# A change to a kernel

A Trainium2 kernel in raw Bass. Each change is traced through the code before it is run; then its result is given, and at the end why.

## The inputs

From the reference program:

~~~python
D_MODEL = 1024
BATCH = 1
SEQ = 1024
DEPTH = 1
DEC_BATCH = 8
DEC_SEQ = 4
PAST_LEN = 1024
PAGE_SIZE = 128
D_MIX = D_MODEL
MLA_HEADS = 8
QK_NOPE_DIM = 64
QK_ROPE_DIM = 32
QK_HEAD_DIM = QK_NOPE_DIM + QK_ROPE_DIM
V_HEAD_DIM = 64
Q_LORA_RANK = 256
KV_LORA_RANK = 128
MLA_WIDTH = MLA_HEADS * V_HEAD_DIM
RET_HEADS = 8
RET_DK = 64
RET_DV = 64
RET_WIDTH = RET_HEADS * RET_DV
RET_CHUNK = 128
ROPE_THETA = 10000.0
QUERY_BLOCK = 128
IN_SIZES = (Q_LORA_RANK, KV_LORA_RANK, QK_ROPE_DIM, RET_HEADS * RET_DK, RET_HEADS * RET_DK, RET_HEADS * RET_DV, RET_WIDTH)
D_IN = sum(IN_SIZES)
PEER_KEYS = 128
PEER_EXPERTS = PEER_KEYS * PEER_KEYS
PEER_HEADS = 8
PEER_QDIM = 256
PEER_TOPK = 16
PEER_BLOCK = 256
EPS = 1e-6
kernel_name = "hymba_mla_retnet_peer_step"
_drawn_inputs = setup_inputs
def setup_inputs(seed: int = 0) -> dict:
    key = jax.random.key(seed)
    ks = jax.random.split(key, 24)
    n_pages = PAST_LEN // PAGE_SIZE
    n_used = DEC_BATCH * n_pages
    n_pool = n_used + n_used // 4
    def nrm(k, shape, scale):
        return jax.random.normal(k, shape, jnp.float32) * scale
    def gain(k, shape):
        return 1.0 + 0.02 * jax.random.normal(k, shape, jnp.float32)
    page_table = jax.random.permutation(ks[0], n_pool)[:n_used].reshape(DEC_BATCH, n_pages).astype(jnp.int32)
    return {
        'x_prompt': nrm(ks[1], (BATCH, SEQ, D_MODEL), 1.0),
        'x_sample': nrm(ks[2], (DEC_BATCH, DEC_SEQ, D_MODEL), 1.0),
        'cache_kv_latent': nrm(ks[3], (DEPTH, n_pool, PAGE_SIZE, KV_LORA_RANK), 1.0),
        'cache_k_rope': nrm(ks[4], (DEPTH, n_pool, PAGE_SIZE, QK_ROPE_DIM), 1.0),
        'state_ret': nrm(ks[5], (DEPTH, DEC_BATCH, RET_HEADS, RET_DK, RET_DV), 0.5),
        'page_table': page_table,
        'attn_norm_w': gain(ks[6], (DEPTH, D_MODEL)),
        'w_in': nrm(ks[7], (DEPTH, D_MODEL, D_IN), D_MODEL ** -0.5),
        'q_a_norm_w': gain(ks[8], (DEPTH, Q_LORA_RANK)),
        'w_uq': nrm(ks[9], (DEPTH, Q_LORA_RANK, MLA_HEADS * QK_HEAD_DIM), Q_LORA_RANK ** -0.5),
        'q_norm_w': gain(ks[10], (DEPTH, QK_HEAD_DIM)),
        'kv_a_norm_w': gain(ks[11], (DEPTH, KV_LORA_RANK)),
        'w_ukv': nrm(ks[12], (DEPTH, KV_LORA_RANK, MLA_HEADS * (QK_NOPE_DIM + V_HEAD_DIM)), KV_LORA_RANK ** -0.5),
        'k_norm_w': gain(ks[13], (DEPTH, QK_HEAD_DIM)),
        'ret_norm_w': gain(ks[14], (DEPTH, RET_WIDTH)),
        'w_o': nrm(ks[15], (DEPTH, D_MIX, D_MODEL), D_MIX ** -0.5),
        'ffn_norm_w': gain(ks[16], (DEPTH, D_MODEL)),
        'w_peer_q': nrm(ks[17], (DEPTH, D_MODEL, PEER_HEADS * PEER_QDIM), D_MODEL ** -0.5),
        'peer_sub_keys1': nrm(ks[18], (DEPTH, PEER_KEYS, PEER_QDIM // 2), (PEER_QDIM // 2) ** -0.5),
        'peer_sub_keys2': nrm(ks[19], (DEPTH, PEER_KEYS, PEER_QDIM // 2), (PEER_QDIM // 2) ** -0.5),
        'peer_u': nrm(ks[20], (DEPTH, PEER_EXPERTS, D_MODEL), D_MODEL ** -0.5),
        'peer_v': nrm(ks[21], (DEPTH, PEER_EXPERTS, D_MODEL), 0.3),
    }
def setup_inputs(seed=0):
    import zlib
    import numpy as np
    out = dict(_drawn_inputs(seed))
    spreads = {}
    factors = {'q_a_norm_w': 8.0,
     'q_norm_w': 7.205,
     'k_norm_w': 8.0,
     'ret_norm_w': 3.692,
     'ffn_norm_w': 2.708}
    for name, (base, spread) in spreads.items():
        noise = np.random.default_rng([zlib.crc32(name.encode()), seed]).standard_normal(out[name].shape)
        drawn = base * np.exp(spread * noise) if base else spread * noise
        out[name] = __import__('jax').numpy.asarray(drawn.astype(out[name].dtype))
    for name, factor in factors.items():
        out[name] = (out[name] * factor).astype(out[name].dtype)
    return out
~~~

## The kernel

This version passes the check below. Parts that the changes do not touch are left out, as marked.

~~~python
from contextlib import ExitStack
import concourse.bass as bass
from concourse import mybir
ALU = mybir.AluOpType
ACT = mybir.ActivationFunctionType
F32 = mybir.dt.float32
I32 = mybir.dt.int32
U32 = mybir.dt.uint32
AX_X = mybir.AxisListType.X
P = 128
D = 1024
DC = D // P
TILES = 8
ST = 32
SEQS, STEPS = 8, 4
PAGES = 8
H = 8
NOPE, ROPE = 64, 32
QK = NOPE + ROPE
QR, KVR = 256, 128
LAT = QR + KVR + ROPE
K = 16
SLOTS = H * K
GROUPS, GS = 4, 32
U_RING, V_RING = 8, 9
PIECE = 256
N_IN, N_LAT, N_O, N_PQ = 10, 2, 4, 8
O_0 = N_IN + N_LAT
# ... lines 29 to 31 left out
B_TILES = (2, 3)
# ... lines 33 to 35 left out
SCALE = QK ** -0.5
LOWEST = -3.0e38
class Steps:
    def __init__(self, eng, sem):
        self.eng, self.sem, self.n, self.last = eng, sem, 0, None
    def done(self, instruction):
        instruction.then_inc(self.sem, 1)
        self.n += 1
        self.last = (self.sem, self.n)
    def raises(self, instruction, sem, value):
        instruction.then_inc(sem, 1)
        self.last = (sem, value)
    def wait(self, behind=0):
        if self.last is None:
            return
        sem, value = self.last
        if behind:
            assert sem is self.sem
            if value > behind:
                self.eng.wait_ge(sem, value - behind)
# ... lines 56 to 85 left out
def in_order(t):
    return S_TILE + 1 if t == TILES else t + (t > S_TILE)
# ... lines 88 to 113 left out
def wide_no(t, j):
    return WIDE_NO[t, j]
def square_no(t, j):
    return SQUARE_NO[t, j]
def over(ap, axis, shape):
    return ap.unsqueeze(axis).to_broadcast(shape)
# ... lines 120 to 126 stand in the diff
                        R_sample):
    with ExitStack() as ctx:
        mix_rows = nc.dram_tensor("mix_rows", (ST, D), F32).ap()
        pair_rows = nc.dram_tensor("pair_rows", (P, D), F32).ap()
        def sb(name, shape, dt=F32):
            return ctx.enter_context(nc.sbuf_tensor(name, shape, dt))
        def sem(name):
            return ctx.enter_context(nc.semaphore(name))
        ps = ctx.enter_context(nc.psum_tensor("ps", [P, 8, 512], F32))
        acc = ps[:, 0:2, :]
        def bank(i, n=P, w=512):
            return ps[0:n, 2 + i, 0:w]
        ident = sb("ident", [P, P])
        attn_wc = sb("attn_wc", [P, DC])
        qa_wc = sb("qa_wc", [P, 2])
        q_wb = sb("q_wb", [P, QK])
        k_wb = sb("k_wb", [P, QK])
        kva_wb = sb("kva_wb", [P, KVR])
# ... lines 145 to 158 stand in the diff
        ss = sb("ss", [P, 4])
        lat = sb("lat", [P, LAT])
        latn = sb("latn", [P, QR + KVR])
        latT = sb("latT", [P, 3, P])
        kT = sb("kT", [P, H, D])
        vN = sb("vN", [P, TILES, 512])
        qT = sb("qT", [P, H, P])
        rq = qT[:, 0:4, :].rearrange("p h q -> p (h q)")
        rk = qT[:, 4:8, :].rearrange("p h q -> p (h q)")
        rv = sb("rv", [P, 512])
        th = sb("th", [P, 512])
        R = sb("R", [P, 4, 64])
        root_x = sb("root_x", [P, 16])
        root_y = sb("root_y", [P, 16])
        root_t = sb("root_t", [P, 16])
        ms8 = sb("ms8", [P, 16])
        mx = sb("mx", [P, H])
# ... lines 176 to 185 left out
        place_p = sb("place_p", [P, P])
        place_s = sb("place_s", [ST, P])
        spread = sb("spread", [ST, P])
# ... lines 189 to 197 left out
        kd = arena[:, 3328:3840]
        sqk = xT[:, :, :].rearrange("p c q -> p (c q)")[:, 0:512]
        inT = xT
        inT_s = arena[:, 0:1024].rearrange("p (h i) -> p h i", h=H)
        osq = sqk
        oret = mix[:, 512:1024]
        rqT = mix[:, 0:512].rearrange("p (r q) -> p r q", r=4)
        rkT = mix[:, 512:1024].rearrange("p (r q) -> p r q", r=4)
        scores = arena[:, 0:2048].rearrange("p (b k) -> p b k", b=2)
# ... lines 207 to 216 left out
        codesT = sb("codesT", [P, 2, SLOTS], U32)
        coefT = sb("coefT", [P, 2, GS])
        Z = sb("Z", [P, GS * GS])
        h_cur = sb("h_cur", [P, D])
# ... lines 221 to 229 stand in the diff
                return wbuf[:, b].rearrange("p c n -> p (c n)")
            ring = (u_ring, v_ring)[(b - 2) // 4]
            at = 2 * ((b - 2) % 4)
            return ring[:, at:at + 2, :].rearrange("p a d -> p (a d)")
# ... lines 234 to 255 left out
        BATCH = 4
        spare_k = kT[:, :, 512:1024]
        spare_v = vN[:, 4:8, :].rearrange("p t c -> p (t c)")
        def of_s(t, one, other):
            return one if t == TILES else other
# ... lines 261 to 305 left out
        prob = arena[:, 1152:2180]
        pT = arena[:, 2304:3456]
# ... lines 308 to 314 stand in the diff
            return spare_k[:, 2 * (b % BATCH) + j // 4, (j % 4) * KVR:(j % 4 + 1) * KVR]
        first_in = sem("first_in")
        const_in = sem("const_in")
        const_set = sem("const_set")
        tile_in = sem("tile_in")
# ... lines 320 to 322 left out
        vec = sem("vector_steps")
        act_s = sem("scalar_steps")
        squares = sem("squares")
        wide_ready = sem("wide_ready")
# ... lines 327 to 330 left out
        lat_stored = sem("lat_stored")
        latT_ps = sem("latT_ps")
        latT_ready = sem("latT_ready")
        th_ready = sem("th_ready")
        rg_ready = sem("rg_ready")
# ... lines 336 to 343 stand in the diff
        kT_ps = sem("kT_ps")
        qT_ready = sem("qT_ready")
        kT_ready = sem("kT_ready")
        rT_ps = sem("rT_ps")
# ... lines 348 to 354 stand in the diff
        scores_ps = sem("scores_ps")
        scores_ready = sem("scores_ready")
# ... lines 357 to 369 left out
        h_moved = sem("h_moved")
# ... lines 371 to 373 left out
        gelu_done = sem("gelu_done")
        coefT_done = sem("coefT_done")
# ... lines 376 to 430 left out
        sT_ready = sem("sT_ready")
# ... lines 432 to 436 left out
        s_pT_b = sem("s_pT_b")
        s_o_ps = sem("s_o_ps")
# ... lines 439 to 445 stand in the diff
        OUT = [4, 4, 4, 2, 2, 2]
# ... lines 447 to 455 left out
        PEER = [[2, 2], [2, 2], [2, 1], [2, 2], [2, 2], [1, 2], [2, 2], [1, 2], [2, 2]]
        TURN_OVER = 4
        def sites():
            bounds = []
            for t in range(TILES + 1):
                at = (t - 1) * SLOTS + sum(sum(two) for two in PEER[TURN_OVER:])
# ... lines 462 to 471 left out
        class Pace:
            def __init__(self, stretch):
                self.stretch, self.bounds, self.step, self.at = stretch, sites(), 0, 0
            def __call__(self):
                upto = self.bounds[self.step]
# ... lines 477 to 482 left out
        def group_no(t, g):
            return GROUPS * t + g
        block = ctx.enter_context(nc.Block())
        @block.sync
        def _(sp):
            def load_tile(t):
                if t:
                    sp.wait_ge(h_moved, t)
                    sp.wait_ge(wide_ready, wide_no(t - 1, 2))
                if t == TILES:
                    sp.dma_start(resid[0:ST], x_sample).then_inc(tile_in, 16)
                    sp.wait_ge(s_mix_out, 16 * 2)
                    sp.dma_start(mix[0:ST], mix_rows).then_inc(s_mix_in, 16)
# ... lines 496 to 502 stand in the diff
                    return
                loaded.add((t, w))
                b, _, held = PIECE_HOME[t, w]
                if held:
                    sp.wait_ge(piece_done, PIECE_AT[held] + 1)
                n = {N_IN: 2 * 768, N_IN + 1: 2 * 512}.get(w, DC * PIECE)
                sp.dma_start(piece_of(t, w)[:, 0:n], weights[w][:, 0:n]).then_inc(w_in_buf[b], 16)
            def store_latents(t, latent, pe, n):
# ... lines 511 to 519 stand in the diff
                    if t in HOSTS and w in (6, 8):
# ... lines 521 to 523 left out
                if t == 0:
                    for w in range(O_0, O_0 + 8):
                        load_piece(0, w)
                if t in GUESTS:
                    load_pair(t)
# ... lines 529 to 553 stand in the diff
                for w in range(O_0 + 2, PQ_0 + 2):
                    load_piece(t, w)
# ... lines 556 to 564 left out
            def load_guest(g):
                sp.wait_ge(dot_done, (g - 2) * SLOTS)
# ... lines 567 to 570 left out
            def load_pair(t):
                sp.wait_ge(piece_done, PIECE_AT[t - 1, PIECES - 1] + 1)
                sp.wait_ge(pair_out, 32 * (GUESTS.index(t) + 1))
# ... lines 574 to 614 left out
            def load_pages_tables(i):
                sp.wait_ge(scores_ready, H * B_TILES[i] + 5)
                sp.dma_start(rpages, rope_pages).then_inc(s_pages_in, 16)
                sp.wait_ge(lat_stored, 32 * (S_TILE + 2))
# ... lines 619 to 621 left out
            def store_states():
# ... lines 623 to 627 left out
                sp.dma_start(mix_rows[:, 512:1024], th[0:ST]).then_inc(s_mix_out, 16)
            load_tile(0)
            for dst, src in ((ident, eye), (attn_wc, attn_w)):
                sp.dma_start(dst[:], src).then_inc(first_in, 16)
            for w in range(2):
# ... lines 633 to 641 stand in the diff
            for w in range(O_0, PIECES):
                load_piece(TILES, w)
                if w == O_0 + 3:
                    store_y(TILES - 2)
            sp.dma_start(R_prompt.rearrange("(r h) k v -> (h k) r v", h=2), R[:]).then_inc(R_stored, 16)
# ... lines 647 to 649 left out
            sp.wait_ge(lat_stored, 32 * (TILES + 1))
# ... lines 651 to 655 left out
        def _(pool):
            pool.iota(iota16[:], [[1, K]], channel_multiplier=0, allow_small_or_imprecise_dtypes=True).then_inc(const_set, 1)
            pool.memset(Z[:], 0.0).then_inc(const_set, 1)
            def u_rows(t, k):
                i = t * SLOTS + k
                if i == 0:
                    pool.wait_ge(first_codes, 1)
                    pool.wait_ge(piece_done, PIECE_AT[0, O_0 + 3] + 1)
                elif i == K:
                    pool.wait_ge(handed, 1)
                elif k % GS == 0:
                    pool.wait_ge(handed, group_no(t, k // GS) + 1)
# ... lines 668 to 673 left out
            def v_rows(t, g, j):
                v = t * SLOTS + g * GS + j
                if v == 0:
                    pool.wait_ge(piece_done, PIECE_AT[0, O_0 + 7] + 1)
                if v >= V_RING:
                    pool.wait_ge(v_done, v - V_RING + 1)
                at = g * GS + (j if t == TILES else (j % 4) * 8 + j // 4)
# ... lines 681 to 697 left out
        def _(pe):
# ... lines 699 to 706 left out
            def v_round(t, g, r):
                if g == 0 and r == 0:
                    set_acc(t)
                if r == 0:
                    pe.wait_ge(Z_ready, group_no(t, g) + 1)
                last = r >= 14 and g == (0 if t == TILES else GROUPS - 1)
                for half in range(2):
                    for j in range(2 * r, 2 * r + 2):
                        c = j % 4
                        v = t * SLOTS + g * GS + j
                        at = (j if t == TILES else 8 * c + j // 4) * GS
# ... lines 718 to 723 left out
            def turn(t, j, src, n):
                if t == TILES and j == 1:
                    pe.wait_ge(s_mix_in, 16)
                else:
                    pe.wait_ge(wide_ready, wide_no(t, j))
# ... lines 729 to 750 left out
            def turn_guest(t):
                pe.wait_ge(g_x_ready, HOSTS.index(t) + 1)
# ... lines 753 to 755 left out
            def guest_piece(t, w):
                if w == 0:
                    pe.wait_ge(g_xT_b, HOSTS.index(t) + 1)
# ... lines 759 to 778 left out
            def project_all(t, n, slots):
# ... lines 780 to 785 left out
                for w in range(N_IN):
# ... lines 787 to 790 left out
                    if t in HOSTS and w == 0:
                        pe.wait_ge(g_xT_a, HOSTS.index(t) + 1)
# ... lines 793 to 813 left out
            def latents(t, n):
                pe.wait_ge(lat_ready, in_order(t) + 1)
# ... lines 816 to 825 left out
            def queries(t, n):
# ... lines 827 to 830 left out
                pe.wait_ge(latT_ready, in_order(t) + 1)
# ... lines 832 to 837 left out
                mm.then_inc(piece_done, 1)
# ... lines 839 to 845 stand in the diff
                for h in range(H):
# ... lines 847 to 853 stand in the diff
            def retention_inner(t, n):
                pe.wait_ge(rT_ready, in_order(t) + 1)
                rqT_, rkT_ = of_s(t, (rqT_s, rkT_s), (rqT, rkT))
                for h in range(H):
                    a = 64 * (h % 2)
                    mm = pe.matmul(ps[0:n, 2 + (0, 5)[h % 2], (h // 2) * P:(h // 2) * P + n],
                                   rkT_[a:a + 64, h // 2, 0:n], rqT_[a:a + 64, h // 2, 0:n], start=True, stop=True)
                mm.then_inc(inner_ps, 1)
# ... lines 862 to 869 stand in the diff
                weights_landed(t, N_IN + 1)
                pe.wait_ge(rotated, in_order(t) + 1)
                uk, uv = ukv_of(t)
                pe.matmul(bank(3), latT[:, 2, :], uk, start=True, stop=True)
                mm = pe.matmul(bank(4), latT[:, 2, :], uv, start=True, stop=True)
# ... lines 875 to 880 stand in the diff
                retention_inner(t, P)
# ... lines 882 to 899 stand in the diff
            def attention(t, s):
                if s < H:
                    if s == 0:
                        pe.wait_ge(o_taken, in_order(t) + 1)
                        pe.wait_ge(qT_ready, t + 1)
                        pe.wait_ge(kT_ready, t + 1)
                    else:
# ... lines 907 to 913 stand in the diff
                    if s >= 2:
# ... lines 915 to 1015 left out
            def batch_softmax(i, slots):
                pe.wait_ge(sT_ready, i + 1)
# ... lines 1018 to 1020 left out
                pe.transpose(ps[:, 5, 304:304 + STEPS], sT[0:STEPS, PAGES].rearrange("p b c -> p (b c)"),
                             ident[0:STEPS, 0:STEPS]).then_inc(s_ps, 1)
# ... lines 1023 to 1026 left out
                pe.transpose(ps[0:STEPS, 5, 0:P], prob[:, 1024:1028], ident[:]).then_inc(s_pT_ps, 1)
# ... lines 1028 to 1040 left out
                pe.transpose(ps[:, 5, 2 * P:3 * P], ol[:, :], ident[:]).then_inc(s_oT_ps, 1)
            def sample_batch(i, slots):
# ... lines 1043 to 1045 left out
                pe.wait_ge(wide_ready, wide_no(t, 1))
# ... lines 1047 to 1064 left out
            def sample_mixer(slots):
                t, n = TILES, ST
                pe.wait_ge(wide_ready, wide_no(S_TILE, 1))
# ... lines 1068 to 1072 left out
                pe.wait_ge(rg_ready, in_order(t) + 1)
# ... lines 1074 to 1078 left out
                pe.transpose(ps[0:64, 4, 0:32], kp2n[0:n, :], ident[0:n, 0:n]).then_inc(s_q_ps, 1)
# ... lines 1080 to 1104 left out
                for h in range(H):
# ... lines 1106 to 1109 left out
                    if h == 0:
                        pe.wait_ge(inner_ready, in_order(t) + 1)
# ... lines 1112 to 1115 left out
                pe.wait_ge(o_taken, in_order(t) + 1)
# ... lines 1117 to 1143 left out
        def _(act):
            own = Steps(act, act_s)
# ... lines 1146 to 1152 stand in the diff
                    act.wait_ge(Zs_set, 1)
                elif group_no(t, g) >= 1:
                    act.wait_ge(v_done, group_no(t, g) * GS)
# ... lines 1156 to 1164 left out
            def put_y(t):
                act.wait_ge(v_done, min((t + 1) * SLOTS, TILES * SLOTS + GS))
# ... lines 1167 to 1190 left out
            def square_sum(src, n, width, at, wide=junk):
                own.wait()
                out = wide if width == D else junk_lat
                return act.activation(out[0:n, 0:width], src, ACT.Square, accum_out=ss[0:n, at:at + 1])
            def norm_in(t, n):
# ... lines 1196 to 1202 stand in the diff
            def norm_guest(g):
                act.wait_ge(g_x_in, 16 * (GUESTS.index(g) + 1))
# ... lines 1205 to 1207 left out
            def guest_turned(t):
                act.wait_ge(g_turned, HOSTS.index(t) + 1)
# ... lines 1210 to 1215 left out
            def take_guest_pieces(t, i):
# ... lines 1217 to 1221 left out
                elif i < 4:
                    if i == 3:
                        act.wait_ge(pair_out, 32 * HOSTS.index(t) + 32)
# ... lines 1225 to 1228 left out
            def lat_squares(t, n):
# ... lines 1230 to 1233 left out
                if t:
                    act.wait_ge(lat_stored, 32 * in_order(t))
# ... lines 1236 to 1272 left out
            def qkv(t):
                own.done(q_squares(t, P))
                if t in B_TILES:
                    act.wait_ge(kv_ps, B_TILES.index(t) + 1)
# ... lines 1277 to 1289 left out
            def retention(t, n, banks):
                act.wait_ge(rT_ps, in_order(t) + 1)
                own.wait()
                rqT_, rkT_ = of_s(t, (rqT_s, rkT_s), (rqT, rkT))
                if t == TILES:
# ... lines 1295 to 1301 stand in the diff
                    w = (t + 1) * P
                    own.raises(act.activation(scores[:, s % 2, 0:w], scores[:, s % 2, 0:w], ACT.Exp, bias=nb[:, s:s + 1],
                                              scale=SCALE, accum_out=sums[:, s:s + 1]), prob_ready, H * t + s + 1)
# ... lines 1305 to 1437 left out
            def batch_softmax(i, slots):
# ... lines 1439 to 1447 left out
                act.wait_ge(y_stored, 16 * (B_TILES[i] - 1))
                own.raises(act.activation(pT[:, 0:512], ps[:, 6, :], ACT.Copy), s_pT_a, i + 1)
                slots()
            def sample_batch(i, slots):
                first, end = BATCH * i, BATCH * (i + 1)
                act.wait_ge(y_stored, 16 * (B_TILES[i] - 1))
                if B_TILES[i] in HOSTS:
                    act.wait_ge(pair_out, 32 * (HOSTS.index(B_TILES[i]) + 1))
# ... lines 1456 to 1501 left out
        def _(dve):
            own = Steps(dve, vec)
            def do(instruction_of, *args, behind=0, **kwargs):
                own.wait(behind)
                own.done(instruction_of(*args, **kwargs))
            def do_signal(sem_, value, instruction_of, *args, behind=0, **kwargs):
                own.wait(behind)
                own.raises(instruction_of(*args, **kwargs), sem_, value)
# ... lines 1510 to 1517 left out
            def make_coefs(t, g):
                at = slice(g * GS, (g + 1) * GS)
# ... lines 1520 to 1527 stand in the diff
                u = u_ring[:, i % U_RING, :]
                dve.tensor_tensor_reduce(u, u, xn[:, t % 2], 1.0, 0.0, ALU.mult, ALU.add,
                                         dots[:, k:k + 1]).then_inc(dot_done, 1)
# ... lines 1531 to 1537 left out
            def hand_numbers(t, g):
                if t >= 2 and g == 0:
                    dve.wait_ge(v_done, SLOTS * (t - 1))
                at = slice(g * GS, (g + 1) * GS)
                do_signal(handed, group_no(t, g) + 1, dve.transpose, codesT[:, t % 2, at], codes[:, t % 2, at])
            def hand_sample():
# ... lines 1544 to 1550 left out
                dve.wait_ge(v_done, SLOTS * (t - 1))
# ... lines 1552 to 1559 left out
            def norm_in(t, n):
                dve.wait_ge(squares, square_no(t, 1))
                at = of_s(t, 1, 0)
# ... lines 1563 to 1573 left out
            def rotate(dst, src, cos, sin, tmp, shape, signal=None):
                half = shape[-1] // 2
# ... lines 1576 to 1582 left out
            def heads(ap, d=64):
                return ap.rearrange("p (h d) -> p h d", d=d)
            def half(ap, a):
                return ap.rearrange("p (r a) d -> p a r d", a=2)[:, a]
            def rotate_retention(t, n, w, b, dst, signal=None):
                if t in GUESTS:
                    dve.wait_ge(pair_in, 16 * (GUESTS.index(t) + 1))
# ... lines 1590 to 1598 left out
            def latents(t, n):
# ... lines 1600 to 1603 left out
                if t:
                    dve.wait_ge(lat_stored, 32 * in_order(t))
# ... lines 1606 to 1608 left out
            def latents_turned(t, n):
                dve.wait_ge(latT_ps, in_order(t) + 1)
# ... lines 1611 to 1624 left out
            def rotated_key(dst, n):
                rows = rope_s if n == ST else rope_t
                do(dve.tensor_tensor, kpw[0:n], lat[0:n, QR + KVR:], k_wb[0:n, NOPE:], ALU.mult)
                rotate(dst.unsqueeze(1), kpw[0:n].unsqueeze(1), rows[0:n, 0:32].unsqueeze(1),
# ... lines 1629 to 1634 stand in the diff
                do(dve.tensor_reduce, ms8[:, 8:16], heads(sqk), AX_X, ALU.add)
                do(dve.tensor_scalar, ms8[:, 8:16], ms8[:, 8:16], ss[:, 3:4], None, ALU.add)
                do(dve.tensor_scalar, root_x[:, 0:16], ms8[:], 1.0 / QK, EPS, ALU.mult, ALU.add)
# ... lines 1638 to 1662 left out
            def group_root(o):
# ... lines 1664 to 1666 left out
                do(dve.tensor_tensor, heads(o), heads(o), over(root_y[0:n, 0:8], 2, [n, H, 64]), ALU.mult)
            def group_gate(o):
                do(dve.tensor_tensor, o, o, ret_wb[:], ALU.mult)
# ... lines 1670 to 1696 stand in the diff
                    dve.wait_ge(probT_ps, H * t + h + 1)
# ... lines 1698 to 1702 left out
                if s == H + 1:
                    dve.wait_ge(pv_ps, H * (t + 1))
                    do(dve.reciprocal, sums[:], sums[:])
                    do_signal(wide_ready, wide_no(t, 1), dve.tensor_tensor, heads(mix[:, 0:512]), heads(bank(4)),
# ... lines 1707 to 1713 stand in the diff
                dve.wait_ge(piece_done, PIECE_AT[t, O_0 + 3] + 1)
                do_signal(h_ready, t + 1, dve.tensor_tensor, resid[0:n, 512:], resid[0:n, 512:], bank(3, n), ALU.add)
            def norm_ffn(t, n):
# ... lines 1717 to 1727 stand in the diff
                    do(dve.max, values[:, 0:8], src, behind=i)
                for values, indices, src, copy in sets:
                    do(dve.max_index, indices[:, 0:8], values[:, 0:8], src, behind=b)
# ... lines 1731 to 1796 left out
            def project(t, n, slots):
                def head_before(h):
# ... lines 1799 to 1805 stand in the diff
                    dve.wait_ge(g_turned, HOSTS.index(t) + 1)
                    do_signal(g_xT_a, HOSTS.index(t) + 1, dve.tensor_tensor, xT_of(t + 1)[:, 0:4], heads(bank(2), P),
                              over(attn_wc[:, 0:4], 2, [P, 4, P]), ALU.mult)
# ... lines 1809 to 1812 left out
                if t == 0:
                    dve.wait_ge(const_in, 16 * N_CONST)
# ... lines 1815 to 1833 left out
            def gate(t, n):
                dve.wait_ge(th_ready, in_order(t) + 1)
# ... lines 1836 to 1841 left out
            def prompt_front(t, slots):
                project(t, P, slots)
                qkv(t, slots)
                slots()
# ... lines 1846 to 1852 stand in the diff
                slots()
# ... lines 1854 to 1894 left out
            def sample_retention(slots):
                t, n = TILES, ST
                dve.wait_ge(inner_ps, in_order(t) + 1)
# ... lines 1898 to 1928 left out
                dve.wait_ge(o_ps, in_order(t) + 1)
# ... lines 1930 to 1936 left out
            def pages_keys(b):
# ... lines 1938 to 1941 left out
                raw, k3, tmp = (heads(a, ROPE) for a in (raw_rows[b % BATCH], kp, kpt))
# ... lines 1943 to 1946 left out
            def key_sums(b, slots):
                c = b % BATCH
                for j in range(PAGES + 1):
# ... lines 1950 to 1954 left out
                    do_signal(kn_taken, m + 1, dve.tensor_reduce, ss_k[0:n, c, j * 8:(j + 1) * 8], heads(sqn[m % 2][0:n, :]), AX_X, ALU.add)
                pages = ss_k[:, c, 0:64].rearrange("p (j h) -> p j h", j=PAGES)
# ... lines 1957 to 1962 stand in the diff
                ry = root_s[1].rearrange("p (b c) -> p b c", b=BATCH)
# ... lines 1964 to 1969 left out
            def batch_softmax(i, slots):
# ... lines 1971 to 1979 left out
                dve.wait_ge(y_stored, 16 * (B_TILES[i] - 1))
# ... lines 1981 to 2054 left out
def shape_constants():
    import numpy as np
    f = np.float32
    def rope(pos, width):
        half = width // 2
        inv = (f(10000.0) ** (-np.arange(half, dtype=f) / f(half))).astype(f)
        ang = pos.astype(f)[:, None] * inv[None, :]
        c, s = np.cos(ang).astype(f), np.sin(ang).astype(f)
        return np.concatenate([c, c, -s, s], 1)
# ... lines 2064 to 2071 stand in the diff
        i = np.arange(c, dtype=f)
        diff = i[None, :] - i[:, None]
        return np.where(diff[None] >= 0, np.exp(lg[:, None, None] * np.maximum(diff, 0)[None]), 0).astype(f)
# ... lines 2075 to 2080 left out
    within = inner(STEPS)
    s_in = np.zeros((ST, H, ST), f)
    for b in range(SEQS):
# ... lines 2084 to 2091 stand in the diff
        s_same=same, eye=np.eye(P),
        place_rows=np.eye(P)[:, [32 * (i % 4) + i // 4 for i in range(P)]],
        place_new=np.array([[float(i // 32 == n % 4 and i % 32 == n // 4) for i in range(P)] for n in range(ST)]),
        spread_new=np.tile(np.eye(ST), (1, 4)),
    )
    return {k: np.ascontiguousarray(v, dtype=f) for k, v in out.items()}
def kernel(x_prompt, x_sample, cache_kv_latent, cache_k_rope, state_ret, page_table, attn_norm_w, w_in,
# ... lines 2099 to 2117 left out
    ins = dict(
# ... lines 2119 to 2125 left out
        ret_w=np.asarray(ret_norm_w)[0], ffn_w=np.asarray(ffn_norm_w)[0],
# ... lines 2127 to 2145 left out
~~~

## The check

Each version is built for the chip and then run in the instruction-level simulator with its race detector on. The run must end, and the outputs must be finite and agree with the reference within bounds. A version can fail by a data race, a semaphore race, a deadlock, NaN or inf, wrong values, a read of memory that it has not written, or a refusal by the build. The simulator fills memory that was never written with NaN and refuses most reads of bytes that still belong to an earlier tile.

## Change 1, to the kernel above

~~~diff
--- before.py
+++ after.py
@@ -120,7 +120,7 @@
 def hybrid_decoder_step(nc, x_prompt, x_sample, cache_latent, cache_rope, state, page_table,
                         attn_w, weights, qa_w, q_w, kva_w, w_ukT, k_w, ret_w,
                         ffn_w, keys1T, keys2T, up_rows, down_rows,
-                        rope_rows, rope_pages, mask_rows, mask_new, decay_in, decay_cross, decay_k,
+                        rope_rows, rope_pages, causal_rows, mask_new, upto_rows, decay_out, decay_k,
                         decay_state, s_decay_in, s_decay_cross, s_decay_k, s_decay_state, s_same,
                         eye, place_rows, place_new, spread_new,
                         y_prompt, y_sample, lat_prompt, pe_prompt, R_prompt, lat_sample, pe_sample,
@@ -145,14 +145,17 @@
         ret_wb = sb("ret_wb", [P, 512])
         k1T = sb("k1T", [P, P])
         k2T = sb("k2T", [P, P])
-        dec_cross = sb("dec_cross", [P, H])
+        dec_out = sb("dec_out", [P, H])
+        causal = sb("causal", [P, P])
+        upto = sb("upto", [P, P])
+        none = causal[:, 0:1]
         dec_k = sb("dec_k", [P, H])
         dec_state = sb("dec_state", [P, 4])
         iota16 = sb("iota16", [P, K])
         ptab = sb("ptab", [1, SEQS * PAGES], I32)
         resid = sb("resid", [P, D])
         rope_t = sb("rope_t", [P, 192])
-        table = sb("table", [P, D])
+        ffn_wb = sb("ffn_wb", [P, D])
         wbuf = sb("wbuf", [P, 2, DC, PIECE])
         xT = sb("xT", [P, DC, P])
         mix = sb("mix", [P, D])
@@ -221,9 +224,6 @@
         codes = sb("codes", [P, 2, SLOTS], U32)
         gates = sb("gates", [P, 2, SLOTS])
         dots = sb("dots", [P, SLOTS])
-        gelus = sb("gelus", [P, SLOTS])
-        coefs = sb("coefs", [P, SLOTS])
-        dec_in = table[:, :].rearrange("p (h i) -> p h i", h=H)
         def piece_of(t, w):
             b = PIECE_HOME[t, w][0]
             if b < 2:
@@ -308,7 +308,7 @@
         sqn = [pT[:, 0:512], pT[:, 512:1024]]
         ss_k = arena[:, 3456:3744].rearrange("p (b c) -> p b c", b=BATCH)
         kpw8 = arena[:, 3744:4000]
-        root_s = (table[:, 0:288], table[:, 288:576], table[:, 576:864])
+        root_s = (lat[:, 0:288], latn[:, 0:288], th[:, 0:288])
         mla_s = qflat[0:ST, 0:512]
         Zs = kT[:, 0]
         def page(b, j):
@@ -336,8 +336,6 @@
         rotated = sem("rotated")
         kd_ready = sem("kd_ready")
         raw_ready = sem("raw_ready")
-        mask_in = sem("mask_in")
-        ffn_in = sem("ffn_in")
         v_ready = sem("v_ready")
         qk_ready = sem("qk_ready")
         qT_ps = sem("qT_ps")
@@ -348,7 +346,7 @@
         rT_ready = sem("rT_ready")
         inner_ps = sem("inner_ps")
         inner_ready = sem("inner_ready")
-        cross_ps = sem("cross_ps")
+        state_ps = sem("state_ps")
         R_ready = sem("R_ready")
         o_ps = sem("o_ps")
         o_taken = sem("o_taken")
@@ -439,7 +437,7 @@
         s_o = sem("s_o")
         s_oT_ps = sem("s_oT_ps")
         s_oT = sem("s_oT")
-        N_CONST = 14
+        N_CONST = 17
         PROJECT = [3, 3, 4, 4, 3, 3]
         QKV = [3, 2, 3, 3, 2, 2]
         ATTEND = [4] * H + [5, 5]
@@ -496,7 +494,6 @@
                     return
                 sp.dma_start(resid[:], x_prompt[t * P:(t + 1) * P, :]).then_inc(tile_in, 16)
                 sp.dma_start(rope_t[:], rope_rows[t * P:(t + 1) * P, :]).then_inc(tile_in, 16)
-                sp.dma_start(table[:], decay_in).then_inc(tile_in, 16)
             loaded = set()
             def load_piece(t, w):
                 if (t, w) in loaded:
@@ -511,9 +508,6 @@
                 sp.wait_ge(lat_ready, in_order(t) + 1)
                 sp.dma_start(latent, latn[0:n, QR:QR + KVR]).then_inc(lat_stored, 16)
                 sp.dma_start(pe, lat[0:n, QR + KVR:LAT]).then_inc(lat_stored, 16)
-            def load_mask(t):
-                sp.wait_ge(inner_ready, in_order(t) + 1)
-                sp.dma_start(table[:, 0:(t + 1) * P], mask_rows[:, (TILES - 1 - t) * P:TILES * P]).then_inc(mask_in, 16)
             def front(t):
                 for w in range(N_IN if t in GUESTS else 0 if t else 2, O_0):
                     load_piece(t, w)
@@ -529,25 +523,15 @@
                 if t >= 2:
                     store_y(t - 2)
                 store_latents(t, lat_prompt[t * P:(t + 1) * P, :], pe_prompt[t * P:(t + 1) * P, :], P)
-                load_mask(t)
                 if t == S_TILE:
                     load_piece(TILES, N_IN)
                     store_latents(TILES, lat_sample, pe_sample, ST)
                 if t in B_TILES:
                     load_pages_tables(B_TILES.index(t))
                 load_piece(t, O_0)
-                if t == B_TILES[0]:
-                    load_piece(t, O_0 + 1)
-                if t in B_TILES:
-                    sp.wait_ge(sT_ready, B_TILES.index(t) + 1)
-                    sp.dma_start(table[:], ffn_w.partition_broadcast(P)).then_inc(ffn_in, 16)
-                if t != B_TILES[0]:
-                    load_piece(t, O_0 + 1)
+                load_piece(t, O_0 + 1)
                 if t == S_TILE:
                     store_states()
-                if t not in B_TILES:
-                    sp.wait_ge(scores_ready, H * (t + 1))
-                    sp.dma_start(table[:], ffn_w.partition_broadcast(P)).then_inc(ffn_in, 16)
                 if t == B_TILES[-1]:
                     sp.wait_ge(s_mla_taken, 1)
                     sp.dma_start(mix_rows[:, 0:512], mla_s).then_inc(s_mix_out, 16)
@@ -633,9 +617,10 @@
                 load_piece(0, w)
             for dst, src in ((kva_wb, kva_w.partition_broadcast(P)), (qa_wc, qa_w),
                              (q_wb, q_w.partition_broadcast(P)), (k_wb, k_w.partition_broadcast(P)),
-                             (ret_wb, ret_w.partition_broadcast(P)), (dec_cross, decay_cross), (dec_k, decay_k),
+                             (ret_wb, ret_w.partition_broadcast(P)), (dec_out, decay_out), (dec_k, decay_k),
                              (dec_state, decay_state), (k1T, keys1T), (k2T, keys2T), (ptab, page_table),
-                             (place_p, place_rows), (place_s, place_new), (spread, spread_new)):
+                             (place_p, place_rows), (place_s, place_new), (spread, spread_new),
+                             (causal, causal_rows), (upto, upto_rows), (ffn_wb, ffn_w.partition_broadcast(P))):
                 sp.dma_start(dst[:], src).then_inc(const_in, 16)
             for t in range(TILES):
                 front(t)
@@ -839,7 +824,6 @@
             def heads_turn(t):
                 pe.wait_ge(qk_ready, t + 1)
                 pe.wait_ge(inner_ready, in_order(t) + 1)
-                pe.wait_ge(R_ready, t + 2)
                 for h in range(H):
                     mm = pe.transpose(ps[0:QK, 2 + (0, 5)[h // 4], (h % 4) * P:(h % 4 + 1) * P], qbuf[:, h, :], ident[:])
                 mm.then_inc(qT_ps, 1)
@@ -847,7 +831,7 @@
                     mm = pe.transpose(ps[0:QK, 2 + (3, 4)[h // 4], (h % 4) * P:(h % 4 + 1) * P], kbuf[:, h, :], ident[:])
                 mm.then_inc(kT_ps, 1)
             def retention_turn(t, n, banks):
-                for src, b in zip((rq, rk), banks):
+                for src, b in zip((rq, of_s(t, rk, kd)), banks):
                     for r in range(4):
                         mm = pe.transpose(ps[:, 2 + b, r * P:r * P + n], src[0:n, r * P:(r + 1) * P], ident[0:n, 0:n])
                 mm.then_inc(rT_ps, 1)
@@ -862,8 +846,12 @@
             def retention_out(t, n):
                 pe.wait_ge(inner_ready, in_order(t) + 1)
                 for h in range(H):
-                    mm = pe.matmul(ps[0:n, 3, h * 64:(h + 1) * 64], (inT if n == P else inT_s)[0:n, h, 0:n], rv[0:n, h * 64:(h + 1) * 64],
-                                   start=True, stop=True)
+                    a, at = 64 * (h % 2), 256 * (h % 2) + (h // 2) * 64
+                    out = ps[0:n, 3, h * 64:(h + 1) * 64] if t == TILES else ps[:, 3 + h % 2, at:at + 64]
+                    mm = pe.matmul(out, (inT if n == P else inT_s)[0:n, h, 0:n], rv[0:n, h * 64:(h + 1) * 64],
+                                   start=True, stop=(t == TILES))
+                    if t < TILES:
+                        mm = pe.matmul(out, rqT[a:a + 64, h // 2, :], R[a:a + 64, h // 2, :], start=False, stop=True)
                 mm.then_inc(o_ps, 1)
             def qkv_and_retention(t, slots):
                 queries(t, P)
@@ -875,6 +863,7 @@
                 mm.then_inc(kv_ps if t in B_TILES else piece_done, 1)
                 slots()
                 pe.wait_ge(rg_ready, in_order(t) + 1)
+                pe.wait_ge(kd_ready, t + 1)
                 retention_turn(t, P, (5, 0))
                 slots()
                 slots()
@@ -882,18 +871,13 @@
                 slots()
                 pe.wait_ge(raw_ready, t + 1)
                 pe.wait_ge(v_ready, t + 1)
-                pe.wait_ge(R_ready, t + 1)
-                pe.wait_ge(kd_ready, t + 1)
                 for h in range(H):
                     a = 64 * (h % 2)
-                    pe.matmul(ps[:, 4 + h % 2, (h // 2) * 64:(h // 2 + 1) * 64], rqT[a:a + 64, h // 2, :], R[a:a + 64, h // 2, :],
-                              start=True, stop=True)
-                for h in range(H):
-                    a = 64 * (h % 2)
-                    mm = pe.matmul(ps[a:a + 64, 6, (h // 2) * 64:(h // 2 + 1) * 64], kd[:, h * 64:(h + 1) * 64],
+                    mm = pe.matmul(ps[a:a + 64, 4, (h // 2) * 64:(h // 2 + 1) * 64], kd[:, h * 64:(h + 1) * 64],
                                    rv[:, h * 64:(h + 1) * 64], start=True, stop=True)
-                mm.then_inc(cross_ps, 1)
-                slots()
+                mm.then_inc(state_ps, 1)
+                slots()
+                pe.wait_ge(R_ready, 2 * t + 1)
                 retention_out(t, P)
                 heads_turn(t)
                 slots()
@@ -907,7 +891,8 @@
                         pe.wait_ge(scores_ready, H * t + s)
                     for c in range(0, (t + 1) * P, 512):
                         e = min(c + 512, (t + 1) * P)
-                        mm = pe.matmul(ps[:, 2 + c // 512, 0:e - c], qT[0:QK, s, :], kT[0:QK, s, c:e], start=True, stop=True)
+                        mm = pe.matmul(ps[:, 2 + c // 512, 0:e - c], qT[0:QK, s, :], kT[0:QK, s, c:e], start=True, stop=(e <= t * P))
+                    mm = pe.matmul(ps[:, 2 + t // 4, (t % 4) * P:(t % 4 + 1) * P], ident[:], causal[:], start=False, stop=True)
                     mm.then_inc(scores_ps, 1)
                 if 1 <= s <= H:
                     pe.wait_ge(prob_ready, H * t + s)
@@ -1146,7 +1131,7 @@
             def gelu(t, g):
                 act.wait_ge(dot_done, t * SLOTS + (g + 1) * GS)
                 at = slice(g * GS, (g + 1) * GS)
-                act.activation(gelus[:, at], dots[:, at], ACT.Gelu).then_inc(gelu_done, 1)
+                act.activation(dots[:, at], dots[:, at], ACT.Gelu).then_inc(gelu_done, 1)
             def make_Z(t, g):
                 act.wait_ge(coefT_done, group_no(t, g) + 1)
                 if t == TILES:
@@ -1196,7 +1181,7 @@
                 if t == TILES:
                     act.wait_ge(s_const_in, 16 * 9)
                 else:
-                    act.wait_ge(tile_in, 48 * (t + 1))
+                    act.wait_ge(tile_in, 32 * (t + 1))
                     if t >= 3:
                         act.wait_ge(y_stored, 16 * (t - 2))
                 own.raises(square_sum(of_s(t, x_s, resid)[0:n, :], n, D, of_s(t, 1, 0), of_s(t, xn_s, junk)), squares, square_no(t, 1))
@@ -1295,7 +1280,7 @@
                     act.wait_ge(acc_set, S_TILE)
                 src = [ps[:, 2 + b, :].rearrange("p (r q) -> p r q", r=4)[:, :, 0:n] for b in banks]
                 own.done(act.activation(rqT_[:, :, 0:n], src[0], ACT.Copy))
-                own.raises(act.activation(rkT_[:, :, 0:n], src[1], ACT.Copy, scale=0.125), rT_ready, in_order(t) + 1)
+                own.raises(act.activation(rkT_[:, :, 0:n], src[1], ACT.Copy, scale=of_s(t, 0.125, 1.0)), rT_ready, in_order(t) + 1)
             def attention(t, s):
                 if s < H:
                     act.wait_ge(scores_ready, H * t + s + 1)
@@ -1520,8 +1505,8 @@
                 dve.wait_ge(gelu_done, group_no(t, g) + 1)
                 if group_no(t, g) >= 2:
                     dve.wait_ge(Z_ready, group_no(t, g) - 1)
-                do(dve.tensor_tensor, coefs[:, at], gelus[:, at], gates[:, t % 2, at], ALU.mult)
-                do_signal(coefT_done, group_no(t, g) + 1, dve.transpose, coefT[:, g % 2], coefs[:, at])
+                do(dve.tensor_tensor, dots[:, at], dots[:, at], gates[:, t % 2, at], ALU.mult)
+                do_signal(coefT_done, group_no(t, g) + 1, dve.transpose, coefT[:, g % 2], dots[:, at])
             def dot(t, k):
                 i = t * SLOTS + k
                 dve.wait_ge(u_in[i % U_RING], 16 * (i // U_RING + 1))
@@ -1629,6 +1614,8 @@
                        rows[0:n, 32:64].unsqueeze(1), sqq[0:n, 512:544].unsqueeze(1), [n, 1, 32])
             def qkv(t, slots):
                 do_signal(kd_ready, t + 1, dve.tensor_tensor, heads(kd), heads(rk[:]), over(dec_k[:], 2, [P, H, 64]), ALU.mult)
+                if t:
+                    do_signal(R_ready, 2 * t + 1, dve.tensor_tensor, R[:], R[:], over(dec_state[:], 2, [P, 4, 64]), ALU.mult)
                 slots()
                 dve.wait_ge(squares, square_no(t, 3))
                 do(dve.tensor_reduce, ms8[:, 0:8], heads(sqq, QK), AX_X, ALU.add)
@@ -1670,27 +1657,22 @@
                 do(dve.tensor_tensor, o, o, th[:], ALU.mult)
             def retention_decay(t):
                 dve.wait_ge(inner_ps, in_order(t) + 1)
-                do(dve.tensor_tensor, half(inT, 0), heads(bank(0), P), half(dec_in, 0), ALU.mult)
-                do_signal(inner_ready, in_order(t) + 1, dve.tensor_tensor, half(inT, 1), heads(bank(5), P), half(dec_in, 1), ALU.mult)
-            def retention_state(t):
-                dve.wait_ge(cross_ps, t + 1)
-                for a in range(2):
-                    do(dve.tensor_tensor, half(heads(oret), a), heads(bank(2 + a, P, 256)),
-                       over(dec_cross[:].rearrange("p (r a) -> p a r", a=2)[:, a], 2, [P, 4, 64]), ALU.mult)
-                do(dve.tensor_tensor, R[:], R[:], over(dec_state[:], 2, [P, 4, 64]), ALU.mult)
-                do_signal(R_ready, t + 2, dve.tensor_tensor, R[:], R[:], heads(bank(4, P, 256)), ALU.add)
+                do(dve.tensor_tensor, half(inT, 0), heads(bank(0), P), over(upto[:], 1, [P, 4, P]), ALU.mult)
+                do_signal(inner_ready, in_order(t) + 1, dve.tensor_tensor, half(inT, 1), heads(bank(5), P), over(upto[:], 1, [P, 4, P]), ALU.mult)
             def retention_sum(t):
                 dve.wait_ge(o_ps, in_order(t) + 1)
-                do_signal(o_taken, in_order(t) + 1, dve.tensor_tensor, oret, bank(1), oret, ALU.add)
+                decay = dec_out[:].rearrange("p (r a) -> p a r", a=2)
+                do(dve.tensor_tensor, half(heads(oret), 0), heads(ps[:, 3, 0:256]), over(decay[:, 0], 2, [P, 4, 64]), ALU.mult)
+                do_signal(o_taken, in_order(t) + 1, dve.tensor_tensor, half(heads(oret), 1), heads(ps[:, 4, 256:512]), over(decay[:, 1], 2, [P, 4, 64]), ALU.mult, behind=1)
+                dve.wait_ge(state_ps, t + 1)
+                do_signal(R_ready, 2 * t + 2, dve.tensor_tensor, R[:], R[:], heads(bank(2, P, 256)), ALU.add)
             def attention(t, s):
-                if s == 0:
-                    dve.wait_ge(mask_in, 16 * (t + 1))
                 if s < H:
                     dve.wait_ge(scores_ps, H * t + s + 1)
                     own.wait()
                     w = (t + 1) * P
-                    own.done(dve.tensor_tensor_reduce(scores[:, s % 2, 0:w], ps[:, 2:4, :].rearrange("p a b -> p (a b)")[:, 0:w], table[:, 0:w],
-                       1.0, LOWEST, ALU.add, ALU.max, mx[:, s:s + 1]))
+                    raw = ps[:, 2:4, :].rearrange("p a b -> p (a b)")[:, 0:w]
+                    own.done(dve.tensor_tensor_reduce(scores[:, s % 2, 0:w], raw, none[:, 0:1].to_broadcast([P, w]), 1.0, LOWEST, ALU.add, ALU.max, mx[:, s:s + 1]))
                     do_signal(scores_ready, H * t + s + 1, dve.tensor_scalar, nb[:, s:s + 1], mx[:, s:s + 1], -SCALE, None, ALU.mult)
                 if 1 <= s <= H and t >= 4:
                     h = s - 1
@@ -1707,7 +1689,7 @@
                               over(sums[:], 2, [P, H, 64]), ALU.mult)
             def out(t, n, slots):
                 if t == TILES:
-                    dve.wait_ge(tile_in, 48 * TILES + 16)
+                    dve.wait_ge(tile_in, 32 * TILES + 16)
                 dve.wait_ge(piece_done, PIECE_AT[t, O_0 + 1] + 1)
                 do(dve.tensor_tensor, resid[0:n, 0:512], resid[0:n, 0:512], bank(2, n), ALU.add)
                 slots()
@@ -1717,11 +1699,10 @@
                 dve.wait_ge(squares, square_no(t, 4))
                 do(dve.tensor_scalar, root_x[0:n, 0:1], ss[0:n, 0:1], 1.0 / D, EPS, ALU.mult, ALU.add)
                 root(n, 1)
-                dve.wait_ge(ffn_in, 16 * min(t + 1, TILES))
                 if t in HOSTS:
                     dve.wait_ge(pair_out, 32 * (HOSTS.index(t) + 1))
                 do_signal(wide_ready, wide_no(t, 2), dve.scalar_tensor_tensor, out=xn[0:n, t % 2], in0=resid[0:n],
-                          scalar=root_y[0:n, 0:1], in1=table[0:n], op0=ALU.mult, op1=ALU.mult)
+                          scalar=root_y[0:n, 0:1], in1=ffn_wb[0:n], op0=ALU.mult, op1=ALU.mult)
             def top16(sets):
                 b = len(sets) - 1
                 for i, (values, indices, src, copy) in enumerate(sets):
@@ -1799,7 +1780,7 @@
                     if t:
                         peer(t - 1, h, P, lambda: None)
                 if t in GUESTS:
-                    dve.wait_ge(tile_in, 48 * (t + 1))
+                    dve.wait_ge(tile_in, 32 * (t + 1))
                 else:
                     turned_copy(t, 0, n, attn_wc)
                 if t in HOSTS:
@@ -1846,7 +1827,6 @@
                 keys(t)
                 slots()
                 retention_decay(t)
-                retention_state(t)
                 slots()
                 retention_sum(t)
                 keys_turned(t)
@@ -1957,6 +1937,7 @@
                 do(dve.tensor_tensor, pages, pages, over(ss_raw[:, b % 2], 2, [P, PAGES, H]), ALU.add)
             def scores_scaled(i):
                 new = ss_k[0:STEPS, :, 64:72]
+                dve.wait_ge(lat_stored, 32 * (in_order(B_TILES[i]) + 1))
                 do(dve.tensor_tensor, new, new, ss_new[0:STEPS, 32 * i:32 * i + 32].rearrange("p (b h) -> p b h", b=BATCH), ALU.add)
                 do(dve.tensor_scalar, root_s[0][:], ss_k.rearrange("p b c -> p (b c)"), 1.0 / QK, EPS, ALU.mult, ALU.add)
                 root(P, 288, root_s)
@@ -2064,8 +2045,8 @@
     pos = np.concatenate([np.arange(TILES * P), TILES * P + np.tile(np.arange(STEPS), SEQS)])
     rope_rows = np.concatenate([rope(pos, ROPE), rope(pos, 64)], 1)
     rope_pages = rope(np.arange(PAGES * P), ROPE).reshape(PAGES, P, 64).transpose(1, 0, 2)
-    q, c = np.arange(P)[:, None], np.arange((2 * TILES - 1) * P)[None, :]
-    mask_rows = np.where(c - (TILES - 1) * P <= q, 0.0, -1e30).astype(f)
+    q, c = np.arange(P)[:, None], np.arange(P)[None, :]
+    causal_rows = np.where(c <= q, 0.0, -1e30).astype(f)
     mask_new = np.where(np.arange(STEPS)[None, :] <= (np.arange(P) % STEPS)[:, None], 0.0, -1e30).astype(f)
     lg = np.log1p(-np.power(f(2.0), f(-5.0) - np.arange(H, dtype=f))).astype(f)
     def inner(c):
@@ -2084,8 +2065,8 @@
         r = slice(b * STEPS, (b + 1) * STEPS)
         s_in[r, :, r] = within.transpose(1, 0, 2)
     out = dict(
-        rope_rows=rope_rows, rope_pages=rope_pages, mask_rows=mask_rows, mask_new=mask_new,
-        decay_in=inner(P).transpose(1, 0, 2), decay_cross=np.exp(lg[None] * (i[:, None] + 1)),
+        rope_rows=rope_rows, rope_pages=rope_pages, causal_rows=causal_rows, mask_new=mask_new,
+        upto_rows=(q <= c), decay_out=np.exp(lg[None] * (i[:, None] + 1 - P)),
         decay_k=np.exp(lg[None] * (P - 1 - i[:, None])) * f(0.125), decay_state=pairs(np.exp(lg * P)),
         s_decay_in=s_in.reshape(ST, H * ST), s_decay_cross=np.exp(lg[None, :, None] * (s[:, None, None] + 1)) * same[:, None, :],
         s_decay_k=np.exp(lg[None] * (STEPS - 1 - s[:, None])) * f(0.125), s_decay_state=pairs(np.exp(lg * STEPS)),
~~~

### Trace

1. The hunks in order.
   - Signature: `causal_rows`, `upto_rows`, `decay_out` replace `mask_rows`, `decay_in`, `decay_cross`.
   - SBUF: `causal`, `upto` and `dec_out` are new, `table` becomes `ffn_wb`, and `gelus`, `coefs`, `dec_in` go.
   - `root_s` moves to `lat`, `latn`, `th`.
   - Semaphores: `mask_in`, `ffn_in` go, `cross_ps` becomes `state_ps`, `N_CONST` is 17.
   - SP: the table, mask and ffn loads go, as does a `sT_ready` wait.
   - PE: `heads_turn` loses a wait, `kd` is transposed, `retention_out` accumulates in banks 3 and 4, state goes to bank 4, and attention adds `causal`.
   - ACT: Gelu in place, `tile_in` counts in 32s, key scale 1.0.
   - DVE: coefs in `dots`, early `R` decay, new decay and sum, scores without the mask table, `lat_stored` wait.
   - Host constants change to match.

2. Space and constants. Two 512-byte tiles come (`causal`, `upto`) and two go (`gelus`, `coefs`); `dec_out` and `ffn_wb` match what they replace. The const list has 14 old entries plus 3, which is 17, and 17 × 16 = 272 is what DVE awaits in `if t == 0: dve.wait_ge(const_in, 16 * N_CONST)`. PE first reads `causal` in `attention(0, 0)`, after `o_taken`, which DVE raises after that wait.

3. `tile_in`. A prompt tile now makes two loads, so 32 per tile. ACT waits 32(t+1), a guest on DVE 32(t+1), the sample 32·8+16 = 272. These agree with eight tiles plus one `x_sample` load.

4. Is the retention algebra the same? `kd` carries g^(127−j)·0.125, and its transpose is copied with scale 1.0, so 0.125 is applied once. `upto[j, i]` is j ≤ i, with key on the partition, as `rkT_` is stationary. The output is scaled by g^(i+1−128), giving g^(i−j). The cross term uses `R` already times g^128, giving g^(i+1). The state becomes g^128·R + kd'v. The smallest g is 31/32, whose power −127 is near 56, so nothing overflows. The sample keeps `rk` and 0.125.

5. `R_ready`. The old wait for t = 0 was value 1, so the initial raise is 1. Tile 0 skips the decay and the sum raises 2; tile 1 decays to 3 and sums to 4; tile 7 decays to 15 and sums to 16. PE waits 2t+1: 1, 3, …, 15. DVE's next decay follows its own `o_ps` wait, so PE's read of `R` is over. Any further `R_ready` wait is among omitted lines.

6. Is the accumulation in `retention_out` broken by `start=True` on the next head? For each head, start=True is followed at once by the start=False matmul on the same columns. The Trainium skill (PSUM — Partial Sum Buffer) states that a first matmul clears the bank's written bits and not its data, so a finished head survives. Even heads use bank 3 columns 0–255, odd heads bank 4 columns 256–511, and state bank 4 columns 0–255: disjoint. The 64-row operands at partition 0 write bank 3 and those at 64 write bank 4, so the two 64-row tiles never share a bank here.

7. `heads_turn` lost `R_ready, t + 2`. It protected banks 5 and 6, where the odd heads' cross products and the state used to be. The function now writes banks 2, 7, 5, 6, while DVE reads banks 3 and 4. Banks 2 and 7 are covered by `inner_ready`; the key and value products in 5 and 6 by `raw_ready` and `v_ready`, which PE awaited earlier. Could attention overwrite bank 4 before the `R` add reads it? At s = 0 it writes banks 2 and 3 only; s ≥ 1 needs `prob_ready`, hence `scores_ready`, which DVE raises after the add. Closed by that chain.

8. `retention_sum` has `behind=1`: the second multiply does not await the first. They write different halves of `oret` and read different banks. `o_taken` is on the second alone. Does it cover the first? The skill's tensor engine page calls the DVE queue strict FIFO, and the VectorE page has a next op start after the pipe empties, with an exception for ops not held. PE also awaits `kT_ready`, and `keys_turned` stands after `retention_sum`. A residual question remains for whoever reads half 0 of `oret` after `o_taken`; lines are omitted there. `top16` leans on the same in-order finish with `behind`, so the detector appears to accept such order.

9. Moving `kd_ready` ahead of `retention_turn`: DVE raises it at the first instruction of `qkv`, needing only the rotated keys, which PE awaits through `rg_ready` anyway. No cycle.

10. Attention. For t = 0: c = 0, e = 128, stop False, then `ident` by `causal` adds to columns 0–127 of bank 2. For t = 3: columns 384–511. For t = 4: the bank 2 matmul stops (512 ≤ 512), bank 3 takes columns 0–127. For t = 7: columns 384–511 of bank 3. The bits were just set, so it adds. ident' × causal is causal[q, c], 0 or −1e30: finite. `none` is column 0, where 0 ≤ q always, so DVE adds zero; one PSUM input, one SBUF input.

11. Gelu in place. ACT writes `dots[:, at]` after `dot_done` reaches the end of that group; DVE's `dot` then touches other columns until the next tile. `make_coefs` awaits `gelu_done`, multiplies in place, and `do_signal` awaits the product before the transpose. The next writer of those columns is `dot` 128 rows later on the same engine, with `own.wait` calls between.

12. `root_s`. `lat`, `latn`, `th` hold 416, 384, 512 columns; 288 fits. The store reads `latn` 256:384, overlapping 256:288; the added `lat_stored` wait, 32·(in_order(t)+1), closes it, as SP issues that store before the batch work. PE's transpose of `latn` is closed by `latT_ps`. `th`: the old `root_s` lay in the mask table, so `scores_scaled` already had to follow the last score; the gate's use of `th` must precede `wide_no(t, 1)`, on which PE's sample batch waits. The exact order and ACT's next write of `th` are in omitted lines, though ACT's batch softmax depends on these roots through the scores.

13. SP order. For tile 3, `load_piece(t, O_0 + 1)` no longer follows `sT_ready`; if its buffer was in use, its wait on `piece_done` guards it. Dropping waits adds no cycle. `ffn_wb` is constant and never overwritten.

14. Weighing. No certain fault appears. The riskiest new access is `root_s` in `lat`, `latn` and `th`, closed for the store by `dve.wait_ge(lat_stored, ...)` and for `th` only by inference; the `behind=1` signal is second. The forecast is that the version passes, with a data race the leading alternative.

Verdict before the run: it passes the check (chance of passing: 75 in 100).

### Result

The version passed the check. It also gave the right result on a Trainium2 chip.

## Why change 1 passed

A near version failed with a data race:

~~~text
RaceCondition: Single-core race (core 0)
READ(resid) without proper synchronization with prior op WRITE(resid) that updates tile_in to 48, but this READ only waited on tile_in >= 32. The prior op is SDMA packets on HWDGE queue of SP (qSPDynamicHW) engines 0,1,2,3,4,5,6,7,8,9,10,11,12,13,14,15 (#43 on engine 0).
Prior Instruction I-107 :  SP DMACopy wait:S[h_moved]>=1 out=[dt.float32@resid_set:[[1024, 128], [1, 1024]]] in=[dt.float32@x_prompt_set+131072:[[1024, 128], [1, 1024]]] queue=qSPDynamicHW mode=Copy oob_is_err=True cce_op=AluOpType.bypass single_packet=False ant_dge_precooked=True  update:S[tile_in]+=16
[cut]
~~~

From that version to this one:

~~~diff
--- before.py
+++ after.py
@@ -487,4 +487,5 @@
                 if t:
                     sp.wait_ge(h_moved, t)
+                    sp.wait_ge(wide_ready, wide_no(t - 1, 2))
                 if t == TILES:
                     sp.dma_start(resid[0:ST], x_sample).then_inc(tile_in, 16)
~~~

With `decay_in` no longer loaded into `table`, only the two loads into `resid` and `rope_t` remain per prompt tile. The place that the near version broke is the reload of `resid`: dropping the table load makes `sp.wait_ge(wide_ready, wide_no(t - 1, 2))` look needless, since `h_moved` already stands before it. It is still needed. `norm_ffn` reads `in0=resid[0:n]` on the Vector engine and raises `wide_no(t, 2)` on that same instruction, so the wait holds the next load until that read has ended.

The near version lacks exactly that wait. Its message shows the write with `wait:S[h_moved]>=1` and its source at `x_prompt_set+131072`, which is 128 × 1024 elements, so tile 1. Tile 0 brings `tile_in` to 32 and this load makes it 48. The racing read had waited only for 32, so it belongs to tile 0. The message does not name that instruction; the likely one is the `scalar_tensor_tensor` with `in1=ffn_wb[0:n]`. The rule that follows from the message and the repair is this: a reload must be ordered after every read of the old bytes, and `h_moved` did not order this one.

Elsewhere, the algebra of the decays, the `R_ready` values 2t+1 and 2t+2, and the split of banks 3 and 4 agree with the code.

The trace in hindsight. The forecast was right. Steps 4 to 7 and 10 decided it, by closing the decay algebra, the `R_ready` counts, the shared banks and the causal add. Step 3 recounts correctly (32 per tile, 32·8+16 = 272) but stops at the counts: no step asks which wait keeps the next load of `resid` behind tile t−1's last read, which is the risk the near version met. Steps 8, 9 and 12 rest partly on left-out lines: who reads `oret` after `o_taken`, what raises `rg_ready`, and when `th` is free. The pass settles those doubts for the simulator's race detector, and the chip gave the right result; one right run there does not prove the order on every timing.

To carry over. When a change removes a load from a group that shares waits, list for each remaining load every reader of the old bytes and the wait that covers it, before treating a wait as belonging to the removed load alone. Matching the semaphore counts does not show that a reload follows the last read.
